# A change to a kernel

A Trainium2 kernel in raw Bass. Each change is traced through the code before it is run; then its result is given, and at the end why.

## The inputs

From the reference program:

~~~python
D_MODEL = 1024
BATCH = 1
SEQ = 512
DEPTH = 1
CHUNK = 64
D_MIX = D_MODEL
D_LRU = D_MIX // 2
LRU_BLOCKS = 8
LRU_BLOCK = D_LRU // LRU_BLOCKS
CONV_WIDTH = 4
LRU_C = 8.0
GLA_HEADS = 4
GLA_DV = (D_MIX - D_LRU) // GLA_HEADS
GLA_DK = GLA_DV // 2
GLA_K = GLA_HEADS * GLA_DK
GLA_V = GLA_HEADS * GLA_DV
GATE_RANK = 16
GATE_TAU = 16.0
D_FF = ((8 * D_MODEL // 3 + 255) // 256) * 256
EPS = 1e-6
SPLIT_SIZES = (D_LRU, D_LRU, GLA_K, GLA_K, GLA_V, GLA_V, GATE_RANK)
P_IN = sum(SPLIT_SIZES)
SPLIT_IDX = tuple(int(v) for v in np.cumsum(SPLIT_SIZES)[:-1])
DEPTH_2 = 2
N_A_LAYERS = DEPTH_2 // 2
N_B_LAYERS = DEPTH_2 - N_A_LAYERS
RMS_EPS = 1e-6
RET_HEADS = 4
RET_QK_DIM = D_MODEL // RET_HEADS
RET_V_DIM = 2 * D_MODEL // RET_HEADS
RET_CHUNK = 128
RET_IN = 2 * RET_HEADS * RET_QK_DIM + 2 * RET_HEADS * RET_V_DIM
FFN_HIDDEN = ((8 * D_MODEL + 3 * 256 - 1) // (3 * 256)) * 256
NSA_HEADS = 16
NSA_GROUPS = 4
NSA_REP = NSA_HEADS // NSA_GROUPS
NSA_HEAD_DIM = 64
def setup_inputs(seed=0):
    out = dict(first_inputs(seed))
    for name, value in second_inputs(seed + 1).items():
        if name != "x":
            out[name + "_2"] = value
    return out
def setup_inputs(seed=0):
    import zlib
    import numpy as np
    out = dict(_drawn_inputs(seed))
    spreads = {}
    factors = {'lru_ba': 8.0, 'lru_bi': 8.0}
    for name, (base, spread) in spreads.items():
        noise = np.random.default_rng([zlib.crc32(name.encode()), seed]).standard_normal(out[name].shape)
        drawn = base * np.exp(spread * noise) if base else spread * noise
        out[name] = __import__('jax').numpy.asarray(drawn.astype(out[name].dtype))
    for name, factor in factors.items():
        out[name] = (out[name] * factor).astype(out[name].dtype)
    return out
~~~

## The kernel

This version passes the check below. Parts that the changes do not touch are left out, as marked.

~~~python
from contextlib import ExitStack
import math
import concourse.bass as bass
import numpy as np
from concourse import mybir
F32 = mybir.dt.float32
F32R = mybir.dt.float32r
ACT = mybir.ActivationFunctionType
ALU = mybir.AluOpType
AX_X = mybir.AxisListType.X
S = 512
EPS = 1e-6
# ... lines 13 to 15 left out
RAW_SLOTS = 3
W_SLOTS = 3
# ... lines 18 to 31 left out
K_TILES = {"w_in_t": 8, "w_out": 8, "ffn1_in": 8, "ffn1_out": 22, "ret_t": 8, "ret_out": 16, "ffn2_in": 8,
           "ffn2_out": 22, "kv_t": 8, "nsa_t": 8, "nsa_out": 8, "ffn3_in": 8, "ffn3_out": 22}
# ... lines 34 to 39 stand in the diff
        return b
    def tile(self, name, m, bank=None):
        kt = K_TILES[name]
        self.first[name, m] = len(self.units)
        self.bank[name, m] = self.turn() if bank is None else bank
        for k in range(0, kt, 8):
            self.units.append((name, m, k * 128, min(8, kt - k) * 128))
    def tokens(self, name, c):
        self.first[name, c] = len(self.units)
        for tt in range(4):
# ... lines 50 to 55 stand in the diff
def plan():
# ... lines 57 to 62 left out
    for m in range(8):
# ... lines 64 to 72 stand in the diff
            p.tile("ret_t", 8 * h + m)
# ... lines 74 to 76 left out
        for m in range(4, 8):
# ... lines 78 to 86 stand in the diff
    for m in range(1, 8):
# ... lines 88 to 94 stand in the diff
        self.sem, self.count, self.value, self.known = sem, 0, {}, False
    def counted(self):
        self.count, self.known = 0, True
    def did(self, *keys):
        self.count += 1
        for key in keys:
            self.value[key] = self.count
        return self.sem
    def at(self, key):
        return self.sem, self.value[key] if self.known else 1
# ... lines 105 to 107 left out
def build(nc, D, out):
    p = plan()
    n_units = len(p.units)
    with ExitStack() as ctx:
        def sem(name):
            return ctx.enter_context(nc.semaphore(name))
        def sb(name, shape, dt=F32, stack=ctx):
            return stack.enter_context(nc.sbuf_tensor(name, shape, dt))
        XT = sb("XT", [128, 8, S])
        AH = sb("AH", [128, 8, S], F32R)
        AL = sb("AL", [128, 8, S], F32R)
        RAW = [sb(f"RAW{i}", [128, 1024]) for i in range(RAW_SLOTS)]
        WH = [sb(f"WH{i}", [128, 1024], F32R) for i in range(W_SLOTS)]
        WL = [sb(f"WL{i}", [128, 1024], F32R) for i in range(W_SLOTS)]
        ident = sb("ident", [128, 128])
        ones = sb("ones", [128, 1])
# ... lines 124 to 130 stand in the diff
        rstok = sb("rstok", [128, 4])
        rso = sb("rso", [128, 16])
        sums = sb("sums", [128, 4])
        sb("origin", [128, 64])
        BANK = [ctx.enter_context(nc.psum_tensor(f"bank{i}", [128, 512], F32)) for i in range(8)]
# ... lines 136 to 152 left out
        HH, HLO, M = {}, {}, {}
# ... lines 154 to 169 left out
            M["ret"] = sb("MR", [128, 8, S], stack=ar)
# ... lines 171 to 201 left out
            M["nsa"] = sb("MN", [128, 8, S], stack=ar)
# ... lines 203 to 210 left out
        s_w1, s_w2, s_out = (sem(n) for n in ("s_w1", "s_w2", "s_out"))
# ... lines 212 to 217 left out
        w_high, x_high, squared, rooted = (signal(n) for n in ("w_high", "x_high", "squared", "rooted"))
        free_a, lru_a, gla_a, gate_a, hid_a, ret_a, kv_a, exped, turned = (
            signal(n) for n in ("free_a", "lru_a", "gla_a", "gate_a", "hid_a", "ret_a", "kv_a", "exped", "turned"))
        w_low, x_low, added, inverse, stream = (signal(n) for n in ("w_low", "x_low", "added", "inverse", "stream"))
        free_v, lru_v, gla_v, gate_v, hid_v, ret_v, kv_v, scaled, weighed, set_v = (
            signal(n) for n in ("free_v", "lru_v", "gla_v", "gate_v", "hid_v", "ret_v", "kv_v", "scaled", "weighed",
                                "set_v"))
# ... lines 225 to 231 left out
        def V(name, i=0, n=1):
            at = VEC_AT[name] + i
            return vec[:, at:at + n]
# ... lines 235 to 237 left out
        eps = small[:, 63:64]
        gain2, once, twice, both = small[:, 36:44], small[:, 44:48], small[:, 48:52], small[:, 52:56]
# ... lines 240 to 245 stand in the diff
        N = len(STEPS)
# ... lines 247 to 261 left out
        def slot(f):
            return 4 * (f % 2) + f // 2
        def sync_program(e):
            for f in range(3):
                e.dma_start(XT[:, f, :], D["xT"][:, f * S:(f + 1) * S]).then_inc(s_x[f], 16)
                weights(e, f)
            for f in range(3, 8):
                e.dma_start(XT[:, f, :], D["xT"][:, f * S:(f + 1) * S]).then_inc(s_x[f], 16)
            for u in range(3, n_units):
# ... lines 271 to 280 stand in the diff
            e.dma_start(RAW[r][:, 0:n], D[name][m, :, at:at + n]).then_inc(s_raw[r], 16)
        def pool_program(e):
# ... lines 283 to 299 left out
            e.wait_ge(*matmul.at(("ffn2_out", 7)))
            e.dma_start(W1[:, :, :], D["cmp_w1"][0]).then_inc(s_w1, 16)
            e.dma_start(W2[:, :, :, :], D["cmp_w2"]).then_inc(s_w2, 16)
            for k in (KCH, KCL):
# ... lines 304 to 310 stand in the diff
            e.memset(CS8, NEG).then_inc(zeroed.did("small"))
# ... lines 312 to 319 left out
        def tensor_program(e):
            tenant = {}
            def enter(b, key):
                if tenant.get(b) is not None:
                    e.wait_ge(*freed(tenant[b]))
# ... lines 325 to 331 stand in the diff
                            enter(b, (name, m))
                        if k == 0:
                            e.wait_ge(*w_high.at(u))
                        if ready:
                            e.wait_ge(*ready[0](kk))
# ... lines 337 to 344 left out
                    if n == 2 and kk == kt - 1:
# ... lines 346 to 351 stand in the diff
            def tile_by_pass(name, m, x):
# ... lines 353 to 355 left out
            def three(name, ms, x, ready, after=None):
                for kk in range(8):
                    for m in ms:
                        part(name, m, kk, x, ready if m == ms[0] else None)
                    if after:
                        after(kk)
# ... lines 362 to 367 left out
            def tokens(name, c, x):
# ... lines 369 to 375 stand in the diff
                            enter(b, (name, c, tt))
                        for k in range(2):
                            kk, sl = 2 * q + k, slice(k * 512, (k + 1) * 512)
# ... lines 379 to 402 left out
            def row_sums(st, n=8):
                enter(4, ("sums", st))
                e.wait_ge(*added.at((st, n - 2)))
                for tt in range(4):
                    if tt == 0:
                        e.matmul(BANK[4][:, 0:1], ACC[:, ROWS[0]], ones[:, :], start=True, stop=False)
                        e.wait_ge(*squared.at((st, n - 1)))
                    else:
                        e.matmul(BANK[4][:, tt:tt + 1], ACC[:, ROWS[tt]], ones[:, :], start=True, stop=False)
                    t = e.matmul(BANK[4][:, tt:tt + 1], SQ[1][:, ROWS[tt]], ones[:, :], start=False, stop=True)
                t.then_inc(matmul.did(("sums", st)))
# ... lines 414 to 423 left out
            def spread(key, src, at=0):
                enter(5, key)
                e.wait_ge(*inverse.at(key))
                for tt in range(4):
                    t = e.matmul(BANK[5][:, ROWS[tt]], src[:, at + tt:at + tt + 1].broadcast_to([128, 128]),
                                 ident[:, :], start=True, stop=True)
                t.then_inc(matmul.did(("spread", key)))
            def fourth(name, m, x, st, squares):
                n = 0
                for q in range(3):
                    for kk in range(8):
                        part(name, m, kk, x, passes=(q,))
                        if n == 0 and squares:
                            row_sums(st)
                        if n == 9:
                            spread(st, rstok)
                        n += 1
            A = (AH, AL)
            def split_of(st):
                return lambda kk: x_high.at((st, kk)), lambda kk: x_low.at((st, kk))
# ... lines 444 to 540 left out
            three("w_out", (0, 1, 2), Mx, mixed_in)
# ... lines 542 to 559 stand in the diff
                    row_sums_of_both()
# ... lines 561 to 603 left out
                spread(("head", h), rso)
# ... lines 605 to 620 stand in the diff
                b = 4 + ht
# ... lines 622 to 724 left out
            for s in range(LAST):
# ... lines 726 to 741 left out
                if queries_in(s):
                    part("nsa_t", *queries_in(s), A)
# ... lines 744 to 756 stand in the diff
                while prepared[0] <= min(u, n_units - 1):
                    v = prepared[0]
# ... lines 759 to 767 stand in the diff
                for q in range(4):
                    ahead(p.first[name, c] + q + LOOK)
            def high(st, f, gain):
                e.activation(AH[:, f, :], XT[:, f, :], ACT.Copy, scale=V(gain, f)).then_inc(x_high.did((st, f)))
            def square_for_pair(st, f):
                if f > 1:
                    if f % 2:
                        e.wait_ge(*matmul.at(("sums", st, f // 2 - 1)))
                    else:
                        e.wait_ge(*added.at((st, f // 2 - 1)))
                e.activation(SQ[f % 2][:, :], XT[:, f, :], ACT.Square).then_inc(squared.did((st, f)))
# ... lines 779 to 787 left out
            def from_bank4(st, n=4, count=1024):
                e.wait_ge(*matmul.at(("sums", st)))
                e.activation(rtok[:, 0:n], BANK[4][:, 0:n], ACT.Sqrt, bias=eps, scale=1.0 / count).then_inc(
                    free_a.did(("sums", st)))
            def fourth(name, m, st, squares):
                u = p.first[name, m]
                ahead(u)
                if squares:
                    from_bank4(st)
                else:
                    e.wait_ge(*free_v.at(("sums", st)))
                    e.activation(rtok[:, 0:4], sums[:, 0:4], ACT.Sqrt, bias=eps, scale=1.0 / 1024).then_inc(
                        rooted.did(st))
                ahead(u + LOOK)
# ... lines 802 to 935 left out
            for f in range(8):
# ... lines 937 to 939 left out
                high("f1", f, "norm2")
# ... lines 941 to 947 stand in the diff
                            before(fi, 2 * j)
# ... lines 949 to 951 left out
                    e.wait_ge(*free_v.at((fi, 2 * j)))
# ... lines 953 to 958 left out
            def branch_out(name, st, key, f):
                b = p.bank[name, f]
                e.wait_ge(*matmul.at((name, f)))
                if f > 2:
                    e.wait_ge(*added.at((st, f - 2)))
                e.activation(SQ[f % 2][:, :] if f else ACC[:, :], BANK[b][:, :], ACT.Square).then_inc(
                    squared.did((st, f)))
                e.activation(M[key][:, f, :], BANK[b][:, :], ACT.Copy).then_inc(free_a.did((name, f)))
# ... lines 967 to 977 stand in the diff
            ahead(p.first["ffn1_in", 3])
# ... lines 979 to 996 left out
            for h in range(4):
# ... lines 998 to 1023 left out
                for et in range(4):
# ... lines 1025 to 1044 stand in the diff
                    e.activation(own[rows], t[rows], ACT.Copy).then_inc(kv_a.did(own_key))
                    return
# ... lines 1047 to 1053 stand in the diff
                    halves(("k", k), T[n % 4], half, KHH[:, k, :], KHH[:, k, :])
            before_tokens("kv_v", 0)
            for tt in range(4):
                e.wait_ge(*matmul.at(("kv_v", 0, tt)))
# ... lines 1058 to 1087 left out
            for s in range(LAST + 3):
# ... lines 1089 to 1110 left out
                for f in range(8):
# ... lines 1112 to 1120 left out
                    if s == out_at(f):
                        e.wait_ge(*matmul.at(("values", 4 * f + 3)))
                        e.wait_ge(*matmul.at(("att", GROUP * (f // 2) + GROUP - 1)))
                        e.activation(KHH[:, slot(f), :], BANK[4 + f % 2][:, :], ACT.Copy).then_inc(
# ... lines 1125 to 1142 stand in the diff
        def vector_program(e):
            prepared = [0]
            def ahead(u):
# ... lines 1146 to 1152 stand in the diff
                ahead(p.first[name, m] + LOOK)
# ... lines 1154 to 1156 left out
            def three_units(name, m):
                for k in range((K_TILES[name] + 7) // 8):
                    ahead(p.first[name, m] + k + LOOK)
            def opening_ahead(name):
                ahead(p.first[name, 0] + LOOK)
            def low(st, f, gain):
                e.wait_ge(*x_high.at((st, f)))
                e.scalar_tensor_tensor(AL[:, f, :], XT[:, f, :], V(gain, f), AH[:, f, :], ALU.mult,
                                       ALU.subtract).then_inc(x_low.did((st, f)))
            def add_pair(st, q):
                e.wait_ge(*squared.at((st, 2 * q + 1)))
                e.tensor_tensor(SQ[1][:, :], SQ[1][:, :], SQ[0][:, :], ALU.add).then_inc(added.did((st, q)))
            def add_square(st, f):
# ... lines 1170 to 1184 stand in the diff
                e.reciprocal(dst[:, 0:n], rtok[:, 0:n]).then_inc(inverse.did(st))
            def fourth(name, m, st, squares):
                u = p.first[name, m]
                ahead(u)
                invert(st, rstok, 4, free_a.at(("sums", st)) if squares else rooted.at(st))
                e.wait_ge(*matmul.at(("spread", st)))
                e.tensor_copy(RS[:, :], BANK[5][:, :]).then_inc(free_v.did(st))
                ahead(u + LOOK)
# ... lines 1193 to 1206 left out
            for f in range(2, 8):
# ... lines 1208 to 1214 stand in the diff
            e.memset(msk[:, 0:S:64], 0.0).then_inc(set_v.did("msk"))
# ... lines 1216 to 1391 left out
            for f in range(8):
# ... lines 1393 to 1396 left out
                if 0 < f < 7:
# ... lines 1398 to 1405 stand in the diff
                    if j > 1:
# ... lines 1407 to 1414 left out
            def hidden(n, j):
                a, c = T[2 * (j % 2)], T[2 * (j % 2) + 1]
                e.wait_ge(*gate_a.at((n, j)))
                e.wait_ge(*free_v.at((f"ffn{n}_in", 2 * j + 1)))
# ... lines 1419 to 1452 stand in the diff
            ffn_in(1, "f1", True)
# ... lines 1454 to 1466 left out
            e.tensor_tensor(twice, BANK[4][:, 4:8], once, ALU.mult).then_inc(free_v.did(("sums", "end1")))
# ... lines 1468 to 1472 left out
            e.tensor_tensor(rstok[:, 0:4], both, once, ALU.mult).then_inc(inverse.did("ret"))
            before("ret_t", 0)
            e.wait_ge(*matmul.at(("spread", "ret")))
            e.tensor_copy(RS[:, :], BANK[5][:, :]).then_inc(free_v.did("ret"))
# ... lines 1477 to 1496 left out
            for h in range(4):
# ... lines 1498 to 1539 left out
                for et in range(4):
# ... lines 1541 to 1543 left out
                    e.tensor_tensor(T[et][:, :], T[et][:, :], OR[:, et, :], ALU.mult).then_inc(gate_v.did(("ret", k)))
                    e.wait_ge(*hid_a.at(("r", k)))
                    e.tensor_tensor(RL[:, k, :], T[et][:, :], RH[:, k, :], ALU.subtract).then_inc(hid_v.did(("r", k)))
            def branch_sums(name, st):
                for f in range(8):
                    three_units(name, f)
# ... lines 1550 to 1564 stand in the diff
                        e.wait_ge(*free_v.at("kv"))
# ... lines 1566 to 1572 stand in the diff
                    own, rest = slice(64 * half, 64 * half + 64), slice(64 - 64 * half, 128 - 64 * half)
                    e.wait_ge(*kv_a.at((("k", k), "own")))
                    e.wait_ge(*free_v.at(("kv_t", n)))
# ... lines 1576 to 1735 left out
            ahead(p.first["nsa_out", 2] + LOOK + 1)
# ... lines 1737 to 1756 stand in the diff
            s.counted()
# ... lines 1758 to 1838 left out
    order = []
# ... lines 1840 to 1846 left out
    d["ret_out"] = feature_tiles(a["ret_w_out_2"][0])
    w = a["kv_w_2"]
    d["kv_t"] = feature_tiles(w, np.r_[0:512, 512:768, 1024:1280])
    d["kv_v"] = token_tiles(w[:, np.r_[768:1024, 1280:1536]])
    w = a["nsa_w_in_2"][0]
    d["nsa_t"] = feature_tiles(w)
    d["nsa_out"] = feature_tiles(a["nsa_w_out_2"][0])
# ... lines 1854 to 1871 left out
~~~

## The check

Each version is built for the chip and then run in the instruction-level simulator with its race detector on. The run must end, and the outputs must be finite and agree with the reference within bounds. A version can fail by a data race, a semaphore race, a deadlock, NaN or inf, wrong values, a read of memory that it has not written, or a refusal by the build. The simulator fills memory that was never written with NaN and refuses most reads of bytes that still belong to an earlier tile. The race detector takes semaphore waits and drains, with what follows from them, as order. Queue order serves between TensorE's matmuls and transposes, except in the row-tile case below; on another engine it does not order a compute instruction's write after an earlier compute instruction's read, whatever the distance. It also counts as data races, when nothing orders them, two engines on one PSUM bank and 32-partition quadrant, reads included; two matmuls from different row tiles of one tiling mode into one bank and quadrant; and two Pool instructions in which different Q7 cores both read or both write the same 16 partitions, the cores being counted from each operand's start partition. A wait on an engine's compute instruction covers its earlier compute instructions. Most reads of SBUF or PSUM bytes last written under another tensor's name are refused, padding included.

## Change 1, to the kernel above

~~~diff
--- before.py
+++ after.py
@@ -34,6 +34,7 @@
 class Plan:
     def __init__(self):
         self.units, self.first, self.bank, self._turn = [], {}, {}, 0
+        self.slot, self.earlier = [], []
     def turn(self):
         b = self._turn
         self._turn = (b + 1) % GEMM_BANKS
@@ -50,6 +51,19 @@
             self.bank[name, c, tt] = self.turn()
         for q in range(4):
             self.units.append((name, c, q * 1024, 1024))
+    def slots(self):
+        last, turn = {}, 0
+        aside = [self.first[name, 1] for name in ("ffn2_in", "kv_t", "ffn3_in")]
+        for u in range(len(self.units)):
+            w = W_SLOTS if u in aside else turn
+            if u not in aside:
+                turn = (turn + 1) % W_SLOTS
+            self.slot.append(w)
+            self.earlier.append(None if w == W_SLOTS else last.get(w))
+            last[w] = u
+    def halved(self, name, tiles):
+        for m in tiles:
+            self.bank[name, m, 0], self.bank[name, m, 1] = self.bank[name, m], m - 1 if len(tiles) == 1 else m
     def end(self, name, m):
         return self.first[name, m] + (K_TILES[name] - 1) // 8
 OPEN_IN = (0, 1, 16, 10)
@@ -64,9 +78,11 @@
         p.tile("w_out", m)
     def ffn(n):
         for m in range(44):
-            p.tile(f"ffn{n}_in", m)
+            p.tile(f"ffn{n}_in", m, bank=None if n == 1 else {4: 6, 5: 4}.get(m))
         for m in range(8):
             p.tile(f"ffn{n}_out", m)
+        if n > 1:
+            p.halved(f"ffn{n}_out", (7,))
     ffn(1)
     for h in range(4):
         for m in range(4):
@@ -78,9 +94,10 @@
             p.tile("ret_t", 8 * h + m)
     for m in range(8):
         p.tile("ret_out", m)
+    p.halved("ret_out", (7,))
     ffn(2)
     for m in range(8):
-        p.tile("kv_t", m, bank={4: 6, 5: 7}.get(m))
+        p.tile("kv_t", m, bank={4: 6, 5: 4}.get(m))
     p.tokens("kv_v", 0)
     for m in (8, 0):
         p.tile("nsa_t", m)
@@ -88,7 +105,9 @@
         p.tile("nsa_t", m, bank=7)
     for m in range(8):
         p.tile("nsa_out", m)
+    p.halved("nsa_out", (6, 7))
     ffn(3)
+    p.slots()
     return p
 class Signal:
     def __init__(self, sem):
@@ -124,7 +143,10 @@
         RS = sb("RS", [128, S])
         ACC = sb("ACC", [128, S])
         SQ = [sb(f"SQ{i}", [128, S]) for i in range(2)]
-        T = [sb(f"T{i}", [128, S]) for i in range(4)]
+        with ExitStack() as over:
+            T = [sb(f"T{i}", [128, S], stack=over) for i in range(4)]
+        WH.append(sb(f"WH{W_SLOTS}", [128, 1024], F32R))
+        WL.append(sb(f"WL{W_SLOTS}", [128, 1024], F32R))
         vec = sb("vec", [128, NVEC])
         small = sb("small", [128, 64])
         rtok = sb("rtok", [128, 16])
@@ -240,6 +262,7 @@
         ZT, msk = T[0], T[3]
         SUM2, SQ2 = T[0], (T[2], T[1])
         ROWS = [slice(tt * 128, (tt + 1) * 128) for tt in range(4)]
+        H = [slice(256 * h, 256 * h + 256) for h in range(2)]
         ORDER = (0, 3, 1, 2)
         TURN_BANKS = (2, 3, 6)
         STEPS = [(f, i, hh, br) for f in range(8) for i in ORDER for br in range(2) for hh in range(2)]
@@ -271,10 +294,11 @@
                 e.wait_ge(*w_high.at(u - RAW_SLOTS))
                 e.wait_ge(*w_low.at(u - RAW_SLOTS))
                 weights(e, u)
-            for f in range(8):
-                e.wait_ge(*stream.at(("out", f)))
-                e.dma_start(out[f], XT[:, f, :]).then_inc(s_out, 16)
-            e.wait_ge(s_out, 128)
+            for h in range(2):
+                for f in range(8):
+                    e.wait_ge(*stream.at(("out", f, h)))
+                    e.dma_start(out[f][:, H[h]], XT[:, f, H[h]]).then_inc(s_out, 16)
+            e.wait_ge(s_out, 256)
         def weights(e, u):
             name, m, at, n = p.units[u]
             r = u % RAW_SLOTS
@@ -304,7 +328,7 @@
                 e.memset(k[:, :, :].bitcast(F32), 0.0).then_inc(zeroed.did("kc"))
             e.memset(VC[:, :, :, :], 0.0).then_inc(zeroed.did("vc"))
             e.wait_ge(s_scr, 16)
-            e.wait_ge(*stream.at(("kv", 7)))
+            e.wait_ge(*stream.at(("kv", 7, 1)))
             bias_table(e, 0)
             bias_table(e, 1)
             e.wait_ge(*kv_v.at(("k", 3)))
@@ -325,7 +349,7 @@
                 tenant[b] = key
             def part(name, m, kk, x, ready=None, passes=(0, 1, 2)):
                 kt, k, u = K_TILES[name], kk % 8, p.first[name, m] + kk // 8
-                b, w, sl = p.bank[name, m], u % W_SLOTS, slice(k * 128, (k + 1) * 128)
+                b, w, sl = p.bank[name, m], p.slot[u], slice(k * 128, (k + 1) * 128)
                 for n in passes:
                     if n == 0:
                         if kk == 0:
@@ -346,6 +370,94 @@
                         t.then_inc(matmul.did(("unit", u), (name, m)))
                     elif n == 2 and k == 7:
                         t.then_inc(matmul.did(("unit", u)))
+            def half_part(name, m, kk, x, h, b, ready=None):
+                kt, k, u = K_TILES[name], kk % 8, p.first[name, m] + kk // 8
+                w, sl = p.slot[u], slice(k * 128, (k + 1) * 128)
+                for n in range(3):
+                    if n == 0 and k == 0:
+                        e.wait_ge(*w_high.at(u))
+                    if n == 2 and k == 0:
+                        e.wait_ge(*w_low.at(u))
+                    if n < 2 and ready:
+                        e.wait_ge(*ready[n](kk, h))
+                    wt, xx = (WH[w], x[0]) if n == 0 else (WH[w], x[1]) if n == 1 else (WL[w], x[0])
+                    t = e.matmul(BANK[b][:, H[h]], wt[:, sl], xx[:, slot(kk) if name == "nsa_out" else kk, H[h]],
+                                 start=kk == 0 and n == 0, stop=kk == kt - 1 and n == 2)
+                return t
+            def last_by_halves(name, x, st):
+                kt = K_TILES[name]
+                if kt == 8:
+                    steps = [(m, h, kk) for h in range(2) for m in (6, 7) for kk in range(8)]
+                    done = 16
+                else:
+                    cut = 8 if kt > 16 else 16
+                    steps = [(7, h, kk) for h in range(2) for kk in range(cut)]
+                    steps += [(7, h, kk) for h in range(2) for kk in range(cut, kt)]
+                    done = steps.index((7, 0, kt - 1)) + 1
+                for n, (m, h, kk) in enumerate(steps):
+                    b, u = p.bank[name, m, h], p.first[name, m] + kk // 8
+                    if kk == 0:
+                        enter(b, (name, m, h))
+                    t = half_part(name, m, kk, x, h, b)
+                    if kk == kt - 1:
+                        t.then_inc(matmul.did((name, m, h), *([("unit", u), (name, m)] if h else [])))
+                    elif h and kk % 8 == 7:
+                        t.then_inc(matmul.did(("unit", u)))
+                    if n == done + 2:
+                        half_row_sums(st, 0)
+                    if n == done + 7:
+                        half_spread(st, 0)
+            def opening(name, st, x, branch):
+                ready = (lambda kk, h: x_high.at((st, kk, h)), lambda kk, h: x_low.at((st, kk, h)))
+                order = sorted(((kk, m) for kk in range(8) for m in range(4)),
+                               key=lambda q: (q[0] + 2 * (q[1] == 3), q[1]))
+                for h in range(2):
+                    for kk, m in order:
+                        b = p.bank[name, m]
+                        if kk == 0 and h == 0:
+                            enter(b, (name, m))
+                        t = half_part(name, m, kk, x, h, b, ready if m == 0 else None)
+                        if h == 1 and kk == 7:
+                            t.then_inc(matmul.did(("unit", p.first[name, m]), (name, m)))
+                        if m == 2 and h == 0 and kk == 0:
+                            half_row_sums(branch, 1)
+                        if m == 2 and h == 0 and kk == 2:
+                            half_spread(branch, 1)
+                        if m == 2 and kk in (3, 5, 7):
+                            half_pair_sums(st, (kk - 3) // 2, h)
+                        if m == 2 and h == 1 and kk == 1:
+                            half_pair_sums(st, 3, 0)
+            def fifth(name, st, x):
+                for n, (q, kk) in enumerate((q, kk) for q in range(3) for kk in range(8)):
+                    part(name, 4, kk, x, passes=(q,))
+                    if n == 2:
+                        half_pair_sums(st, 3, 1)
+                    if n == 13:
+                        spread(st, rstok)
+            def half_row_sums(st, h):
+                if h == 0:
+                    enter(4, ("sums", st))
+                e.wait_ge(*added.at((st, 6, h)))
+                e.wait_ge(*squared.at((st, 7, h)))
+                for tt in (2 * h, 2 * h + 1):
+                    e.matmul(BANK[4][:, tt:tt + 1], ACC[:, ROWS[tt]], ones[:, :], start=True, stop=False)
+                    t = e.matmul(BANK[4][:, tt:tt + 1], SQ[1][:, ROWS[tt]], ones[:, :], start=False, stop=True)
+                t.then_inc(matmul.did(("sums", st, h)))
+            def half_spread(st, h):
+                enter(5 - h, ("branch", st, h))
+                e.wait_ge(*inverse.at((st, h)))
+                for tt in (2 * h, 2 * h + 1):
+                    t = e.matmul(BANK[5 - h][:, ROWS[tt]], rstok[:, tt:tt + 1].broadcast_to([128, 128]), ident[:, :],
+                                 start=True, stop=True)
+                t.then_inc(matmul.did(("spread", st, h)))
+            def half_pair_sums(st, q, h):
+                if q == 0 and h == 0:
+                    enter(7, ("sums", st))
+                e.wait_ge(*added.at((st, q, h)))
+                for tt in (2 * h, 2 * h + 1):
+                    t = e.matmul(BANK[7][:, 4 * tt + q:4 * tt + q + 1], SQ[1][:, ROWS[tt]], ones[:, :], start=True,
+                                 stop=True)
+                t.then_inc(matmul.did(("sums", st, q, h)))
             def tile(name, m, x, ready=None):
                 for kk in range(K_TILES[name]):
                     part(name, m, kk, x, ready)
@@ -369,7 +481,7 @@
                 key = (name, c)
                 for q in range(4):
                     u = p.first[key] + q
-                    w = u % W_SLOTS
+                    w = p.slot[u]
                     for tt in range(4):
                         b = p.bank[name, c, tt]
                         if q == 0:
@@ -542,18 +654,24 @@
             tile_by_pass("w_out", 3, Mx)
             for m in range(4, 8):
                 tile("w_out", m, Mx)
-            def ffn(n, st, squares):
+            def ffn(n, st, branch=None):
                 fi, fo = f"ffn{n}_in", f"ffn{n}_out"
-                three(fi, (0, 1, 2), A, split_of(st), None if squares else lambda f: pair_sums(st, f))
-                fourth(fi, 3, A, st, squares)
-                for m in range(4, 44):
+                if n == 1:
+                    three(fi, (0, 1, 2), A, split_of(st))
+                    fourth(fi, 3, A, st, True)
+                    tile(fi, 4, A)
+                else:
+                    opening(fi, st, A, branch)
+                    fifth(fi, st, A)
+                for m in range(5, 44):
                     tile(fi, m, A)
                 X = (HH[n], HLO[n])
-                ready = (lambda kk: hid_a.at((n, kk)), lambda kk: hid_v.at((n, kk)))
-                tile(fo, 0, X, ready)
-                for m in range(1, 8):
+                tile(fo, 0, X, (lambda kk: hid_a.at((n, kk)), lambda kk: hid_v.at((n, kk))))
+                for m in range(1, 7):
                     tile(fo, m, X)
-            ffn(1, "f1", True)
+                if n == 1:
+                    tile(fo, 7, X)
+            ffn(1, "f1")
             for h in range(4):
                 if h == 0:
                     tile("ret_t", 0, A, split_of("ret"))
@@ -605,16 +723,14 @@
                 tile("ret_t", 8 * h + 7, A)
             X = (RH, RL)
             tile("ret_out", 0, X, (lambda kk: hid_a.at(("r", kk)), lambda kk: hid_v.at(("r", kk))))
-            for m in range(1, 8):
+            for m in range(1, 7):
                 tile("ret_out", m, X)
-            row_sums("ret_out")
-            spread("ret_out", rstok)
-            ffn(2, "f2", False)
-            row_sums("end2")
-            spread("end2", rstok)
-            three("kv_t", (0, 1, 2), A, split_of("kv"), lambda f: pair_sums("kv", f))
-            fourth("kv_t", 3, A, "kv", False)
-            for m in range(4, 8):
+            last_by_halves("ret_out", X, "ret_out")
+            ffn(2, "f2", "ret_out")
+            last_by_halves("ffn2_out", (HH[2], HLO[2]), "end2")
+            opening("kv_t", "kv", A, "end2")
+            fifth("kv_t", "kv", A)
+            for m in range(5, 8):
                 tile("kv_t", m, A)
             tokens("kv_v", 0, A)
             def hidden(i, ht, lps):
@@ -744,13 +860,13 @@
             K = (KHH, KLL)
             three("nsa_out", (0, 1, 2), K, split_of("o"))
             tile_by_pass("nsa_out", 3, K)
-            for m in range(4, 8):
+            for m in range(4, 6):
                 tile("nsa_out", m, K)
-            row_sums("nsa_out")
-            spread("nsa_out", rstok)
-            ffn(3, "f3", False)
-            row_sums("end3")
-            spread("end3", rstok)
+            last_by_halves("nsa_out", K, "nsa_out")
+            ffn(3, "f3", "nsa_out")
+            last_by_halves("ffn3_out", (HH[3], HLO[3]), "end3")
+            half_row_sums("end3", 1)
+            half_spread("end3", 1)
         def scalar_program(e):
             prepared = [0]
             def ahead(u):
@@ -759,9 +875,16 @@
                     prepared[0] += 1
                     n = p.units[v][3]
                     e.wait_ge(*landed(v))
-                    if v >= W_SLOTS:
-                        e.wait_ge(*matmul.at(("unit", v - W_SLOTS)))
-                    e.activation(WH[v % W_SLOTS][:, 0:n], RAW[v % RAW_SLOTS][:, 0:n], ACT.Copy).then_inc(w_high.did(v))
+                    if p.earlier[v] is not None:
+                        e.wait_ge(*matmul.at(("unit", p.earlier[v])))
+                    elif v == p.first["ffn2_in", 1]:
+                        e.wait_ge(*hid_v.at(("r", 15)))
+                    elif v == p.first["kv_t", 1]:
+                        e.wait_ge(*hid_v.at((2, 21)))
+                    elif v == p.first["ffn3_in", 1]:
+                        e.wait_ge(*matmul.at(("values", N // 4 - 1)))
+                        e.wait_ge(*kv_v.at(("q", 15)))
+                    e.activation(WH[p.slot[v]][:, 0:n], RAW[v % RAW_SLOTS][:, 0:n], ACT.Copy).then_inc(w_high.did(v))
             def before(name, m):
                 ahead(p.first[name, m] + LOOK)
             def before_tokens(name, c):
@@ -941,7 +1064,7 @@
                 square_for_sum("f1", f, XT[:, f, :])
             def ffn_in(n, st, squares):
                 fi = f"ffn{n}_in"
-                fourth(fi, 3, st, squares)
+                fourth(fi, 3 if n == 1 else 4, st, squares)
                 for j in range(22):
                     if j > 0:
                         if j > 1:
@@ -967,11 +1090,62 @@
             def three_units(name, m):
                 for k in range((K_TILES[name] + 7) // 8):
                     ahead(p.first[name, m] + k + LOOK)
-            def norm_in(st, gain):
+            def half_square(name, st, f, h):
+                e.wait_ge(*matmul.at((name, f, h)))
+                e.wait_ge(*added.at((st, f - 2)))
+                e.activation(SQ[f % 2][:, H[h]], BANK[p.bank[name, f, h]][:, H[h]], ACT.Square).then_inc(
+                    squared.did((st, f, h)))
+            def half_copy(name, key, f, h):
+                e.activation(M[key][:, f, H[h]], BANK[p.bank[name, f, h]][:, H[h]], ACT.Copy).then_inc(
+                    free_a.did((name, f, h)))
+            def half_root(st, h):
+                e.wait_ge(*matmul.at(("sums", st, h)))
+                e.activation(rtok[:, 2 * h:2 * h + 2], BANK[4][:, 2 * h:2 * h + 2], ACT.Sqrt, bias=eps,
+                             scale=1.0 / 1024).then_inc(free_a.did(("root", st, h), *([("sums", st)] if h else [])))
+            def half_high(st, f, h, gain):
+                e.wait_ge(*stream.at((st, f, h)))
+                e.activation(AH[:, f, H[h]], XT[:, f, H[h]], ACT.Copy, scale=V(gain, f)).then_inc(
+                    x_high.did((st, f, h)))
+            def half_square_for_pair(st, f, h, branch):
+                if f == 0:
+                    e.wait_ge(*added.at((branch, 6, h)))
+                elif f == 1:
+                    e.wait_ge(*matmul.at(("sums", branch, h)))
+                elif f % 2:
+                    e.wait_ge(*matmul.at(("sums", st, f // 2 - 1, h)))
+                else:
+                    e.wait_ge(*added.at((st, f // 2 - 1, h)))
+                e.activation(SQ[f % 2][:, H[h]], XT[:, f, H[h]], ACT.Square).then_inc(squared.did((st, f, h)))
+            def branch_end(name, st, key, to=None):
+                two = K_TILES[name] == 8
+                if two:
+                    half_square(name, st, 6, 0)
+                    half_copy(name, key, 6, 0)
+                half_square(name, st, 7, 0)
+                half_copy(name, key, 7, 0)
+                half_root(st, 0)
+                if two:
+                    half_square(name, st, 6, 1)
+                    half_copy(name, key, 6, 1)
+                if to:
+                    ahead(p.first[to, 2])
+            def norm_in(name, st, key, to, new, gain):
+                half_high(new, 0, 0, gain)
+                half_square(name, st, 7, 1)
+                half_high(new, 1, 0, gain)
+                ahead(p.first[to, 3])
+                half_high(new, 2, 0, gain)
+                half_root(st, 1)
+                half_copy(name, key, 7, 1)
+                half_square_for_pair(new, 0, 0, st)
+                half_square_for_pair(new, 1, 0, st)
+                for f in range(3, 8):
+                    half_high(new, f, 0, gain)
+                    half_square_for_pair(new, f - 1, 0, st)
+                half_square_for_pair(new, 7, 0, st)
                 for f in range(8):
-                    e.wait_ge(*stream.at((st, f)))
-                    high(st, f, gain)
-                    square_for_pair(st, f)
+                    half_high(new, f, 1, gain)
+                    half_square_for_pair(new, f, 1, st)
             def opening_ahead(name):
                 ahead(p.first[name, 0] + LOOK)
             opening_ahead("ffn1_in")
@@ -1025,20 +1199,20 @@
                     k = 4 * h + et
                     e.wait_ge(*gate_v.at(("ret", k)))
                     e.activation(RH[:, k, :], T[et][:, :], ACT.Copy).then_inc(hid_a.did(("r", k)))
-            for f in range(8):
+            for f in range(7):
                 three_units("ret_out", f)
                 branch_out("ret_out", "ret_out", "ret", f)
-            opening_ahead("ffn2_in")
-            from_bank4("ret_out")
-            norm_in("f2", "ffn_pre0")
+            three_units("ret_out", 7)
+            branch_end("ret_out", "ret_out", "ret", "ffn2_in")
+            norm_in("ret_out", "ret_out", "ret", "ffn2_in", "f2", "ffn_pre0")
             ffn_in(2, "f2", False)
-            for f in range(8):
+            for f in range(7):
                 three_units("ffn2_out", f)
                 branch_out("ffn2_out", "end2", 2, f)
-            opening_ahead("kv_t")
-            from_bank4("end2")
-            norm_in("kv", "kv_norm")
-            fourth("kv_t", 3, "kv", False)
+            three_units("ffn2_out", 7)
+            branch_end("ffn2_out", "end2", 2, "kv_t")
+            norm_in("ffn2_out", "end2", 2, "kv_t", "kv", "kv_norm")
+            fourth("kv_t", 4, "kv", False)
             def halves(own_key, t, half, own, other, *waits):
                 rows, rest = slice(64 * half, 64 * half + 64), slice(64 - 64 * half, 128 - 64 * half)
                 if other is None:
@@ -1047,7 +1221,8 @@
                 e.activation(own[rows], t[rows], ACT.Copy).then_inc(kv_a.did((own_key, "own")))
                 e.activation(other[rest], t[rows], ACT.Copy).then_inc(kv_a.did(own_key))
             for n in range(4, 8):
-                before("kv_t", n)
+                if n > 4:
+                    before("kv_t", n)
                 e.wait_ge(*free_v.at(("kv_t", n)))
                 for half in range(2):
                     k = 4 * (n // 2 - 2) + 2 * (n % 2) + half
@@ -1125,18 +1300,23 @@
                             x_high.did(("o", f)))
             before("nsa_out", 0)
             ahead(p.first["nsa_out", 2] + LOOK + 1)
-            for f in range(8):
+            for f in range(6):
                 if f > 2:
                     before("nsa_out", f)
                 branch_out("nsa_out", "nsa_out", "nsa", f)
-            opening_ahead("ffn3_in")
-            from_bank4("nsa_out")
-            norm_in("f3", "ffn_pre1")
+            before("nsa_out", 6)
+            before("nsa_out", 7)
+            branch_end("nsa_out", "nsa_out", "nsa", "ffn3_in")
+            norm_in("nsa_out", "nsa_out", "nsa", "ffn3_in", "f3", "ffn_pre1")
             ffn_in(3, "f3", False)
-            for f in range(8):
+            for f in range(7):
                 three_units("ffn3_out", f)
                 branch_out("ffn3_out", "end3", 3, f)
-            from_bank4("end3")
+            three_units("ffn3_out", 7)
+            branch_end("ffn3_out", "end3", 3)
+            half_square("ffn3_out", "end3", 7, 1)
+            half_root("end3", 1)
+            half_copy("ffn3_out", 3, 7, 1)
         def ret_silu(e, h, et):
             e.wait_ge(*free_v.at(("ret_t", 8 * h + 4 + et)))
             e.activation(T[et][:, :], T[et][:, :], ACT.Silu).then_inc(gate_a.did(("ret", 4 * h + et)))
@@ -1146,7 +1326,7 @@
                 while prepared[0] <= min(u, n_units - 1):
                     v = prepared[0]
                     prepared[0] += 1
-                    n, r, w = p.units[v][3], v % RAW_SLOTS, v % W_SLOTS
+                    n, r, w = p.units[v][3], v % RAW_SLOTS, p.slot[v]
                     e.wait_ge(*w_high.at(v))
                     e.tensor_tensor(WL[w][:, 0:n], RAW[r][:, 0:n], WH[w][:, 0:n], ALU.subtract).then_inc(w_low.did(v))
             def before(name, m):
@@ -1170,15 +1350,16 @@
                 e.wait_ge(*squared.at((st, f)))
                 if f > 1:
                     e.wait_ge(*added.at((st, f - 1)))
-                e.tensor_tensor(ACC[:, :], ACC[:, :], SQ[f % 2][:, :], ALU.add).then_inc(added.did((st, f)))
+                e.tensor_tensor(ACC[:, :], ACC[:, :], SQ[f % 2][:, :], ALU.add).then_inc(
+                    added.did((st, f), *(((st, 6, 0), (st, 6, 1)) if f == 6 else ())))
             def add_gained(f):
                 e.wait_ge(*squared.at(("gained", f)))
                 if f > 1:
                     e.wait_ge(*added.at(("gained", f - 1)))
                 e.tensor_tensor(SUM2[:, :], SUM2[:, :], SQ2[f % 2][:, :], ALU.add).then_inc(added.did(("gained", f)))
-            def reduce_sums(st):
-                e.wait_ge(*matmul.at(("sums", st, 3)))
-                e.tensor_reduce(sums[:, :], BANK[4][:, 0:16].rearrange("p (a f) -> p a f", f=4), AX_X,
+            def reduce_sums(st, bank, last):
+                e.wait_ge(*matmul.at(last))
+                e.tensor_reduce(sums[:, :], BANK[bank][:, 0:16].rearrange("p (a f) -> p a f", f=4), AX_X,
                                 ALU.add).then_inc(free_v.did(("sums", st)))
             def invert(st, dst, n, after):
                 e.wait_ge(*after)
@@ -1208,7 +1389,7 @@
                 low("a", f, "norm1")
                 if f % 2:
                     add_pair("a", f // 2)
-            reduce_sums("a")
+            reduce_sums("a", 4, ("sums", "a", 3))
             fourth("w_in_t", OPEN_IN[3], "a", False)
             e.memset(msk[:, :], 1.0).then_inc(set_v.did("msk1"))
             e.wait_ge(*set_v.at("msk1"))
@@ -1398,8 +1579,10 @@
                     add_square("f1", f)
             def ffn_in(n, st, squares):
                 fi = f"ffn{n}_in"
-                fourth(fi, 3, st, squares)
+                fourth(fi, 3 if n == 1 else 4, st, squares)
                 e.wait_ge(*free_v.at(st))
+                if n > 1:
+                    e.wait_ge(*matmul.at((fi, 1)))
                 scaled_out(T[0][:, :], fi, 0)
                 scaled_out(T[1][:, :], fi, 1)
                 for j in range(1, 22):
@@ -1419,34 +1602,66 @@
                 e.tensor_tensor(a[:, :], a[:, :], c[:, :], ALU.mult).then_inc(gate_v.did((n, j)))
                 e.wait_ge(*hid_a.at((n, j)))
                 e.tensor_tensor(HLO[n][:, j, :], a[:, :], HH[n][:, j, :], ALU.subtract).then_inc(hid_v.did((n, j)))
-            def stream_in(st, scale, update, gain):
-                scale(0)
-                update(0)
-                scale(1)
-                low(st, 0, gain)
-                update(1)
-                scale(2)
-                for f in range(1, 8):
-                    if f < 7:
-                        update(f + 1)
-                        if f % 2:
-                            add_pair(st, f // 2)
-                    if f < 6:
-                        scale(f + 2)
-                    low(st, f, gain)
-                add_pair(st, 3)
-                reduce_sums(st)
-            def post_norm(st, key, post, to):
-                def scale(f):
+            def half_add_square(st, h):
+                e.wait_ge(*squared.at((st, 6, h)))
+                e.wait_ge(*added.at((st, 5)))
+                e.tensor_tensor(ACC[:, H[h]], ACC[:, H[h]], SQ[0][:, H[h]], ALU.add).then_inc(added.did((st, 6, h)))
+            def half_invert(st, h):
+                e.wait_ge(*free_a.at(("root", st, h)))
+                e.reciprocal(rstok[:, 2 * h:2 * h + 2], rtok[:, 2 * h:2 * h + 2]).then_inc(inverse.did((st, h)))
+            def half_low(st, f, h, gain):
+                e.wait_ge(*x_high.at((st, f, h)))
+                e.scalar_tensor_tensor(AL[:, f, H[h]], XT[:, f, H[h]], V(gain, f), AH[:, f, H[h]], ALU.mult,
+                                       ALU.subtract).then_inc(x_low.did((st, f, h)))
+            def half_add_pair(st, q, h):
+                e.wait_ge(*squared.at((st, 2 * q + 1, h)))
+                e.tensor_tensor(SQ[1][:, H[h]], SQ[1][:, H[h]], SQ[0][:, H[h]], ALU.add).then_inc(
+                    added.did((st, q, h)))
+            def branch_end(name, st, to=None):
+                two = K_TILES[name] == 8
+                if two:
+                    half_add_square(st, 0)
+                half_invert(st, 0)
+                if two:
+                    half_add_square(st, 1)
+                if to:
+                    ahead(p.first[to, 2])
+            def stream_in(st, scale, update, gain, branch, to):
+                for h in range(2):
+                    scale(0, h)
+                    update(0, h)
+                    scale(1, h)
+                    half_low(st, 0, h, gain)
+                    update(1, h)
+                    scale(2, h)
+                    for f in range(1, 8):
+                        if f < 7:
+                            update(f + 1, h)
+                        if f > 2 and f % 2:
+                            half_add_pair(st, f // 2 - 1, h)
+                        if f < 6:
+                            scale(f + 2, h)
+                        half_low(st, f, h, gain)
+                        if h == 0 and f == 1:
+                            ahead(p.first[to, 3])
+                            half_invert(branch, 1)
+                    half_add_pair(st, 3, h)
+                reduce_sums(st, 7, ("sums", st, 3, 1))
+            def post_norm(name, st, key, post, to):
+                def scale(f, h):
                     if f == 0:
-                        e.wait_ge(*matmul.at(("spread", st)))
-                    e.scalar_tensor_tensor(M[key][:, f, :], M[key][:, f, :], V(post, f), BANK[5][:, :], ALU.mult,
-                                           ALU.mult).then_inc(scaled.did((st, f), *([st] if f == 7 else [])))
-                def update(f):
-                    e.wait_ge(*scaled.at((st, f)))
+                        e.wait_ge(*matmul.at(("spread", st, h)))
+                    if f == 7:
+                        e.wait_ge(*free_a.at((name, 7, h)))
+                    e.scalar_tensor_tensor(M[key][:, f, H[h]], M[key][:, f, H[h]], V(post, f),
+                                           BANK[5 - h][:, H[h]], ALU.mult, ALU.mult).then_inc(
+                        scaled.did((st, f, h), *([("branch", st, h)] if f == 7 else [])))
+                def update(f, h):
+                    e.wait_ge(*scaled.at((st, f, h)))
                     if st == "ret_out":
                         e.wait_ge(*stream.at(("x2", f)))
-                    e.tensor_tensor(XT[:, f, :], XT[:, f, :], M[key][:, f, :], ALU.add).then_inc(stream.did((to, f)))
+                    e.tensor_tensor(XT[:, f, H[h]], XT[:, f, H[h]], M[key][:, f, H[h]], ALU.add).then_inc(
+                        stream.did((to, f, h)))
                 return scale, update
             opening_ahead("ffn1_in")
             ahead(p.first["ffn1_in", 3])
@@ -1550,15 +1765,13 @@
                     if 0 < f < 7:
                         add_square(st, f)
             branch_sums("ret_out", "ret_out")
-            opening_ahead("ffn2_in")
-            invert("ret_out", rstok, 4, free_a.at(("sums", "ret_out")))
-            stream_in("f2", *post_norm("ret_out", "ret", "mix_post0", "f2"), "ffn_pre0")
+            branch_end("ret_out", "ret_out", "ffn2_in")
+            stream_in("f2", *post_norm("ret_out", "ret_out", "ret", "mix_post0", "f2"), "ffn_pre0", "ret_out", "ffn2_in")
             ffn_in(2, "f2", False)
             branch_sums("ffn2_out", "end2")
-            opening_ahead("kv_t")
-            invert("end2", rstok, 4, free_a.at(("sums", "end2")))
-            stream_in("kv", *post_norm("end2", 2, "ffn_post0", "kv"), "kv_norm")
-            fourth("kv_t", 3, "kv", False)
+            branch_end("ffn2_out", "end2", "kv_t")
+            stream_in("kv", *post_norm("ffn2_out", "end2", 2, "ffn_post0", "kv"), "kv_norm", "end2", "kv_t")
+            fourth("kv_t", 4, "kv", False)
             def kv_tile(n):
                 if n < 4:
                     if n == 0:
@@ -1566,7 +1779,8 @@
                     scaled_out(CK[:, n, :], "kv_t", n)
                     return
                 t = T[n % 4]
-                before("kv_t", n)
+                if n > 4:
+                    before("kv_t", n)
                 scaled_out(t[:, :], "kv_t", n)
                 for half in range(2):
                     k = 4 * (n // 2 - 2) + 2 * (n % 2) + half
@@ -1737,20 +1951,22 @@
             for f in range(8):
                 if f > 2:
                     before("nsa_out", f)
-                if 0 < f < 7:
+                if 0 < f < 6:
                     add_square("nsa_out", f)
-            opening_ahead("ffn3_in")
-            invert("nsa_out", rstok, 4, free_a.at(("sums", "nsa_out")))
-            stream_in("f3", *post_norm("nsa_out", "nsa", "mix_post1", "f3"), "ffn_pre1")
+            branch_end("nsa_out", "nsa_out", "ffn3_in")
+            stream_in("f3", *post_norm("nsa_out", "nsa_out", "nsa", "mix_post1", "f3"), "ffn_pre1", "nsa_out", "ffn3_in")
             ffn_in(3, "f3", False)
             branch_sums("ffn3_out", "end3")
-            invert("end3", rstok, 4, free_a.at(("sums", "end3")))
-            scale, update = post_norm("end3", 3, "ffn_post1", "out")
-            for f in range(8):
-                scale(f)
-                if f:
-                    update(f - 1)
-            update(7)
+            branch_end("ffn3_out", "end3")
+            scale, update = post_norm("ffn3_out", "end3", 3, "ffn_post1", "out")
+            for h in range(2):
+                for f in range(8):
+                    scale(f, h)
+                    if f:
+                        update(f - 1, h)
+                    if h == 0 and f == 3:
+                        half_invert("end3", 1)
+                update(7, h)
         for program in (tensor_program, sync_program, pool_program, scalar_program, vector_program):
             program(Counting())
         for s in signals:
~~~

### Trace

1. The diff, hunk by hunk.
- `Plan`: adds `slot`, `earlier`, `slots()` and `halved()`. The second tile of ffn2_in, kv_t and ffn3_in takes weight slot 3.
- Banks: tiles 4 and 5 of ffn2/3_in and kv_t go to banks 6 and 4. Last tiles get a second bank: 6, or 6 and 7 for nsa_out.
- Buffers: `WH[3]`, `WL[3]` are laid over T0..T3. `H` is two column halves.
- sync: sixteen half stores, `s_out` to 256. pool: the stream key gains a half.
- tensor: `half_part`, `last_by_halves`, `opening`, `fifth`, half sums (banks 4, 7), half spreads (banks 5, 4).
- scalar and vector: half squares, copies, roots, inverses, highs, lows, pairs and updates, and new waits before slot 3.

2. Space and overlay. The T tiles are 4 × 2048 = 8192 bytes. `WH[3]` and `WL[3]` are 4096 each, so they fill the same 8192 bytes, `WH[3]` over T0/T1 and `WL[3]` over T2/T3. No growth. Slot 3 indexes the appended element, since each list starts with three.

3. Can slot 3 be written while T is live, or T read under the wrong name?
- ffn2_in: scalar waits `hid_v.at(("r", 15))`. That vector subtract reads T[3], follows the other `et`, and itself waits `hid_a` (r,15), so scalar's T reads are covered too. Vector writes `WL[3]` after `w_high`, hence after the same wait.
- kv_t: `hid_v.at((2, 21))` ends the last use of T2/T3, and j=20 precedes it.
- ffn3_in: the last `values` matmul and `kv_v` (q,15). The T readers in attention are left out; the waits name both ends of that phase.
- Back to T: ffn2/3 vector waits `matmul.at((fi, 1))`, which includes the `WL[3]` pass, before `scaled_out` fills T[0] and T[1]. kv writes T[0] first for tile 4, whose matmul is later on TensorE than tile 1's. Each T is rewritten in full before it is read. Closed on the printed lines.

4. Slot rotation. For ret_out → ffn2_in the last units are 7a, 7b. Turn order gives in0 after 6b, in2 after 7a, in3 after 7b, in4 after in0. For ffn2_out → kv_t: t0 after 7a, t2 after 7b, t3 after 7c. For nsa_out: in0 after 5, in2 after 6, in3 after 7. Units are posted only in half 1, after both halves have read them: `elif h and kk % 8 == 7`.

5. Can `ahead(p.first[to, 2])` in scalar `branch_end` deadlock? With kt=22, steps are 8+8+14+14 = 44, `done`=30; row sums at n=32, spread at n=37. 7b is posted at h=1, kk=15, also n=37, before the spread. The spread waits `inverse((st,0))`, which vector produces before its own `ahead`. kt=16: 32 steps, `done`=16, events at 18 and 23, with 7a at 23. kt=8: the same, unit 6 at 23. Neither side waits on the other in a ring.

6. PSUM accumulation in `opening`. Half 1 starts (`start=True`) in the same bank as half 0. All kk of half 0 finish before half 1 begins, and the Trainium skill's PSUM page says such a start clears bits over the bank, not data. In `last_by_halves` with kt=22 the two open groups interleave, but in different banks (a GEMM bank and 6), so neither clears the other.

7. Bank 4 conflicts. PE writes sums h=0, scalar reads columns 0:2 in `half_root(st,0)`, then PE writes columns 2:4. Is that ordered? `half_row_sums(branch, 1)` follows `half_spread(.,0)`, which waits the inverse, which waits the root. Closed. `half_spread(.,1)` enters bank 4 with tenant ("sums", st), freed by `half_root` h=1. Tile 5 enters with tenant ("branch", st, 1), posted by `scaled` at f=7, h=1. Bank 5 passes from half 0 to `spread(st, rstok)` by the same key.

8. Does `freed` find these keys? Its body is left out. ("ret_out",7,0) exists in both `free_a` and `scaled`. Before the change ("ret_out",f) did as well, and ret_out's later tiles could not enter if `scaled` were chosen, because it needs the end of ret_out. So `free_a` is the answer there.

9. Opening, half 0. PE kk=0 needs x_high/x_low (0,0). Vector makes scale 0, update 0, scale 1, low 0. Scalar makes high 0, then square (7,1), high 1, prepares in3, high 2, root 1. PE posts sums (branch,1) at kk=0, m=2, so the root can run. At kk=2 the spread waits `half_invert(branch, 1)`, which vector issues after low 1 and `ahead(in3)`; those need only high 1 and scalar's preparation, which waits the already-issued last unit. Tile m=3 lags two steps, so in3 is needed only after that.

10. Pair chain. Half 0: square 2 waits added(0); vector adds pair 0 at f=3 after square 1; PE sums it at kk=3; square 3 waits that; square 5 waits kk=5, square 7 waits kk=7. Half 1 middle trip: square 4 waits added(1,1), made at vector f=5, which needs square 3 and low 4, both available. Last: pair (3,1) is summed in `fifth` at n=2, then `reduce_sums` waits it on bank 7. No ring.

11. SQ, ACC and M hazards. Square 0 waits added(branch,6,h), the last reader of SQ[0]. Square 1 waits the branch sums, the PE reader of SQ[1]. `half_square` waits added(f−2). In `branch_sums`, f=6 posts both half keys; in nsa the loop stops at 5 and `half_add_square` does each half. `scale(7,h)` waits its copy; copies of f<7 precede `half_root`, which precedes the spread.

12. rstok: `invert` rewrites 0:4 after `scale(0,1)` waited spread (st,1), so PE's reads are over. rtok's rewrite follows `reduce_sums`.

13. End. PE issues half 1 sums and spread after `last_by_halves`; vector inverts at f=3 of half 0; scalar has rooted by then. Sixteen stores × 16 = 256, the value waited for.

14. Weighing: no printed line leaves an access unordered, a wait unmet or a value altered. The riskiest new access is the slot 3 write over T for ffn3_in, closed by the two waits on `values` and `kv_v`; the unseen attention lines keep some doubt. The forecast is that the check is passed.

Verdict before the run: it passes the check (chance of passing: 80 in 100).

### Result

The version passed the check.

## Why change 1 passed

A near version failed with a data race:

~~~text
PsumBankConflict: PSUM bank conflict (core 0): PE WRITE(bank5) and the earlier DVE READ(bank5) both use PSUM bank 5, partitions 0-31, and nothing orders them: the earlier instruction is DVE instruction #632 and engine PE is only synchronized with DVE instructions through #629.
[cut]
~~~

From that version to this one:

~~~diff
--- before.py
+++ after.py
@@ -445,9 +445,8 @@
                 t.then_inc(matmul.did(("sums", st, h)))
             def half_spread(st, h):
-                if h == 0:
-                    enter(5, ("branch", st))
+                enter(5 - h, ("branch", st, h))
                 e.wait_ge(*inverse.at((st, h)))
                 for tt in (2 * h, 2 * h + 1):
-                    t = e.matmul(BANK[5][:, ROWS[tt]], rstok[:, tt:tt + 1].broadcast_to([128, 128]), ident[:, :],
+                    t = e.matmul(BANK[5 - h][:, ROWS[tt]], rstok[:, tt:tt + 1].broadcast_to([128, 128]), ident[:, :],
                                  start=True, stop=True)
                 t.then_inc(matmul.did(("spread", st, h)))
@@ -1655,7 +1654,7 @@
                     if f == 7:
                         e.wait_ge(*free_a.at((name, 7, h)))
-                    e.scalar_tensor_tensor(M[key][:, f, H[h]], M[key][:, f, H[h]], V(post, f), BANK[5][:, H[h]],
-                                           ALU.mult, ALU.mult).then_inc(
-                        scaled.did((st, f, h), *([("branch", st)] if (f, h) == (7, 1) else [])))
+                    e.scalar_tensor_tensor(M[key][:, f, H[h]], M[key][:, f, H[h]], V(post, f),
+                                           BANK[5 - h][:, H[h]], ALU.mult, ALU.mult).then_inc(
+                        scaled.did((st, f, h), *([("branch", st, h)] if f == 7 else [])))
                 def update(f, h):
                     e.wait_ge(*scaled.at((st, f, h)))
~~~

The riskiest place is the overlap of half 1's spread with half 0's scaling. In `opening`, `half_spread(branch, 1)` is issued at `kk == 2` of half 0. It waits `inverse.at((st, h))`, which vector posts at `f == 1` of half 0. At that point `scale(4, 0)` to `scale(7, 0)` are still to come, and they read the half 0 spread in bank 5.

The near version put both spreads in `BANK[5]` and called `enter` only for `h == 0`. The matmuls of half 1 were therefore ordered only behind that inverse and behind the `x_low` wait of tile 0 at `kk == 2`, issued just before. That wait reaches `half_low(st, 2, 0, gain)`, which follows `scale(4, 0)`, so `scale(5, 0)` to `scale(7, 0)` stay uncovered. The message fits this: PE writes bank 5, DVE #632 read it, and PE is synchronized with DVE only through #629. Counted in vector's compute instructions, #629 fits that `half_low`, followed by `update(4, 0)`, `half_add_pair(st, 0, 0)` and, as #632, `scale(5, 0)`. Disjoint columns do not help. The message counts bank and partitions, and the Trainium skill's PSUM page says a TensorE write and a VectorE read collide per bank and quadrant.

Now `BANK[5 - h]` puts half 1 in bank 4, and `enter(5 - h, ("branch", st, h))` waits for its last tenant, `("sums", st)`, posted by `half_root` with `h` 1. Bank 5 is next entered by `spread(st, rstok)`, bank 4 by tile 5. Their keys are posted by `scaled` at `f == 7` of each half. The body of `freed` is left out.

The trace in hindsight. Step 7 decided it. It followed bank 4 from the sums to the spread of half 1 and on to tile 5, and bank 5 from half 0 to `spread(st, rstok)`, by the keys that hold. It did not ask which half 0 reads are still running when half 1's spread is written, so the reason for two banks is missing. Step 14 named the slot 3 overlay as riskiest; the near run broke in the banks.

"The same key" in step 7 is loose: bank 5 is held under `("branch", st, 0)`, not the half 1 key. Recounted: 44 steps, `done` 30, events at 32 and 37; 16 × 16 = 256.

Step 8 inferred the left-out `freed`, and step 3 leaned on left-out attention lines. The pass settles both doubts for the simulator; a chip is not run.

To carry over. When a PSUM result is split into column halves so that producer and consumer overlap, check whether the second half's matmuls share a bank with another engine's unfinished reads of the first; disjoint columns in one bank and quadrant still conflict.
